# A change to a kernel

A Trainium2 kernel in Tile. Each change is traced through the code before it is run; then its result is given, and at the end why.

## The inputs

From the reference program:

~~~python
D_MODEL = 1024
BATCH = 1
SEQ = 512
DEPTH = 2
N_A_LAYERS = DEPTH // 2
N_B_LAYERS = DEPTH - N_A_LAYERS
CONV_WIDTH = 31
HEAD_DIM = 64
N_HEADS = D_MODEL // HEAD_DIM
N_KV_HEADS = N_HEADS // 4
GROUP = N_HEADS // N_KV_HEADS
WINDOW = 128
BLOCK = 128
N_BUCKETS = 32
MAX_DISTANCE = 128
D_FF = -(-8 * D_MODEL // (3 * 256)) * 256
EPS = 1e-6
NEG_INF = -1e30
kernel_name = "yoco_conformer_swa_sink_hybrid"
_drawn_inputs = setup_inputs
def setup_inputs(seed: int = 0) -> dict:
    key = jax.random.key(seed)
    ks = jax.random.split(key, 24)
    f32 = jnp.float32
    D, HD, KVD = D_MODEL, N_HEADS * HEAD_DIM, N_KV_HEADS * HEAD_DIM
    nrm = lambda k, shape, scale: jax.random.normal(k, shape, f32) * scale
    gain = lambda k, shape: 1.0 + 0.05 * jax.random.normal(k, shape, f32)
    return {
        "x": jax.random.normal(ks[0], (BATCH, SEQ, D), f32),
        "norm_mix": gain(ks[1], (DEPTH, D)),
        "norm_ffn": gain(ks[2], (DEPTH, D)),
        "conv_w_pw1": nrm(ks[3], (N_A_LAYERS, D, 2 * D), D ** -0.5),
        "conv_b_pw1": nrm(ks[4], (N_A_LAYERS, 2 * D), 0.02),
        "conv_w_dw": nrm(ks[5], (N_A_LAYERS, CONV_WIDTH, D), CONV_WIDTH ** -0.5),
        "conv_b_dw": nrm(ks[6], (N_A_LAYERS, D), 0.02),
        "conv_ln_g": gain(ks[7], (N_A_LAYERS, D)),
        "conv_ln_b": nrm(ks[8], (N_A_LAYERS, D), 0.02),
        "conv_w_pw2": nrm(ks[9], (N_A_LAYERS, D, D), D ** -0.5),
        "conv_b_pw2": nrm(ks[10], (N_A_LAYERS, D), 0.02),
        "norm_kv": gain(ks[11], (D,)),
        "w_kv": nrm(ks[12], (D, 2 * KVD), D ** -0.5),
        "w_q": nrm(ks[13], (N_B_LAYERS, D, HD), D ** -0.5),
        "w_o": nrm(ks[14], (N_B_LAYERS, HD, D), HD ** -0.5),
        "sinks": nrm(ks[15], (N_B_LAYERS, N_HEADS), 0.5),
        "rel_bias": nrm(ks[16], (N_BUCKETS, N_HEADS), 0.5),
        "ffn_w_up": nrm(ks[17], (DEPTH, D, 2 * D_FF), D ** -0.5),
        "ffn_w_down": nrm(ks[18], (DEPTH, D_FF, D), D_FF ** -0.5),
        "norm_final": gain(ks[19], (D,)),
    }
def setup_inputs(seed=0):
    import zlib
    import numpy as np
    out = dict(_drawn_inputs(seed))
    spreads = {}
    factors = {'conv_b_pw1': 3.659, 'conv_ln_b': 4.162, 'norm_kv': 4.739, 'sinks': 8.0}
    for name, (base, spread) in spreads.items():
        noise = np.random.default_rng([zlib.crc32(name.encode()), seed]).standard_normal(out[name].shape)
        drawn = base * np.exp(spread * noise) if base else spread * noise
        out[name] = __import__('jax').numpy.asarray(drawn.astype(out[name].dtype))
    for name, factor in factors.items():
        out[name] = (out[name] * factor).astype(out[name].dtype)
    return out
~~~

## The kernel

This version passes the check below. Parts that the changes do not touch are left out, as marked.

~~~python
from contextlib import ExitStack, nullcontext
import numpy as np
import concourse.bass as bass
import concourse.tile as tile
from concourse import mybir
from concourse.masks import make_identity
from concourse._compat import with_exitstack
F32 = mybir.dt.float32
F32R = mybir.dt.float32r
AF = mybir.ActivationFunctionType
ALU = mybir.AluOpType
PSUM = bass.MemoryType.PSUM
DRAM = bass.MemoryType.DRAM
P = 128
D = 1024
S = 512
FF = 2816
KT = D // P
FT = FF // P
TAPS = 31
PAD = TAPS - 1
NH = 16
HD = 64
NBLK = S // P
BAND = 2 * P
NBUCKET = 32
EPS = 1e-6
# ... lines 28 to 38 stand in the diff
_c = 0
for _n, _k in (("mix0", 8), ("mix1", 8), ("ffn0", 8), ("ffn1", 8), ("b1", 16), ("bdw", 8),
               ("lng", 8), ("lnb", 8), ("b2", 8), ("kv", 8), ("fin", 8)):
    PARAM_COLS[_n] = _c
    _c += _k
NPARAM = _c
def chunk_plan():
    plan = []
    def pw2():
        for g in range(2):
            for kp in range(KT // 2):
                plan.append(("pw2", kp, g))
    def ffn(layer, lo, hi):
        for pair in range(lo, hi):
            for half in range(2):
                for which in range(2):
                    plan.append(("up", layer, pair, half, which))
# ... lines 56 to 64 stand in the diff
    ffn(0, *HALVES0[1])
    for part in range(2):
        for half in range(2):
            plan.append(("kv", part, half))
    for g in range(2):
        for kp in range(KT // 2):
            plan.append(("q", kp, g))
    for part in range(2):
        for g in range(2):
            for kp in range(2):
                plan.append(("o", part * 2 + kp, g))
    ffn(1, *HALVES1[0])
# ... lines 77 to 83 stand in the diff
    q = w["w_q"][0][:, HEAD_COLS]
    o = w["w_o"][0][HEAD_COLS, :]
    for i, c in enumerate(CHUNKS):
        if c[0] == "pw1":
            t = w["conv_w_pw1"][0][:, c[1] * P:(c[1] + 1) * P].reshape(KT, P, P)
        elif c[0] in ("kv", "up"):
            if c[0] == "kv":
                src, half, col = w["w_kv"], c[2], c[1] * 256
            else:
                src, half, col = w["ffn_w_up"][c[1]], c[3], c[4] * FF + c[2] * 256
            t = src[half * 512:(half + 1) * 512, col:col + 256].reshape(4, P, 256)
        else:
            src = {"pw2": w["conv_w_pw2"][0], "q": q, "o": o}.get(c[0])
            if src is None:
                src = w["ffn_w_down"][c[1]]
            kp, g = c[-2], c[-1]
            t = src[kp * 256:(kp + 1) * 256, g * 512:(g + 1) * 512].reshape(2, P, 512)
        out[i].reshape(P, t.shape[0], t.shape[2])[...] = t.transpose(1, 0, 2)
    return out
def lay_params(w):
    vecs = {
        "mix0": w["norm_mix"][0], "mix1": w["norm_mix"][1],
        "ffn0": w["norm_ffn"][0], "ffn1": w["norm_ffn"][1],
        "b1": w["conv_b_pw1"][0], "bdw": w["conv_b_dw"][0],
        "lng": w["conv_ln_g"][0], "lnb": w["conv_ln_b"][0],
        "b2": w["conv_b_pw2"][0], "kv": w["norm_kv"], "fin": w["norm_final"],
    }
    return np.concatenate([vecs[n].reshape(-1, P) for n in PARAM_COLS]).T.copy()
def band_onehot():
    dist = np.arange(128)
    half = NBUCKET // 2
    ratio = np.log(np.maximum(dist, 1).astype(np.float32) / half) / np.float32(np.log(128 / half))
    large = np.minimum(half + (ratio * (NBUCKET - half)).astype(np.int32), NBUCKET - 1)
    bucket = np.where(dist < half, dist, large)
# ... lines 118 to 124 left out
def hybrid_trunk(ctx: ExitStack, tc: tile.TileContext, xT, W, prm_in, wdw_in, sinks, relb, onehot, outT):
    nc = tc.nc
    cpool = ctx.enter_context(tc.tile_pool(name="const", bufs=1))
    quads = ctx.enter_context(tc.tile_pool(name="quads", bufs=11))
    wpool = ctx.enter_context(tc.tile_pool(name="wts", bufs=3))
    tmp = ctx.enter_context(tc.tile_pool(name="tmp", bufs=5))
    small = ctx.enter_context(tc.tile_pool(name="small", bufs=4))
    ps = ctx.enter_context(tc.tile_pool(name="ps", bufs=8, space=PSUM))
    dpool = ctx.enter_context(tc.tile_pool(name="dram", bufs=1, space=DRAM))
    ctr = [0]
    def uid(s):
        ctr[0] += 1
        return f"{s}{ctr[0]}"
    def bank():
        return ps.tile([P, 512], F32, tag="bank", name=uid("bank"))
    def quad(dt=F32R):
        return quads.tile([P, 4, 512], dt, tag="quad", name=uid("quad"))
    def temp():
        return tmp.tile([P, 512], F32, tag="tmp", name=uid("tmp"))
    def f32(ap):
        return ap.bitcast(F32)
    stream = {"dma": 0, "split": 0, "use": 0}
    raws, splits = {}, {}
    DMA_AHEAD, SPLIT_AHEAD = 6, 2
    lo_engine = [nc.vector]
    def load(upto):
        while stream["dma"] < min(len(PLAN), upto):
            i = stream["dma"]
            r = wpool.tile([P, 1024], F32, tag="raw", name=uid("raw"), bufs=4)
            nc.sync.dma_start(r, W[CHUNK_AT[PLAN[i]]])
            raws[i] = r
            stream["dma"] += 1
    def advance():
        u = stream["use"]
        load(u + DMA_AHEAD)
        while stream["split"] < min(len(PLAN), u + SPLIT_AHEAD):
# ... lines 161 to 167 stand in the diff
            lo = wpool.tile([P, 1024], F32R, tag="wlo", name=uid("wlo"))
# ... lines 169 to 176 stand in the diff
                background.pop(0)
# ... lines 178 to 187 stand in the diff
        i = stream["use"]
# ... lines 189 to 198 stand in the diff
    class Act:
        def __init__(self, n, w=512):
            self.per = 2048 // w
            self.q = [tuple(quads.tile([P, self.per, w], F32R, tag="quad", name=uid("quad")) for _ in range(2))
                      for _ in range(-(-n // self.per))]
# ... lines 204 to 220 stand in the diff
    nc.gpsimd.memset(ones_c, 1.0)
    ones_m = cpool.tile([P, P], F32, tag="ones_m", name="ones_m")
    nc.gpsimd.memset(ones_m, 1.0)
    mean_m = cpool.tile([P, P], F32, tag="mean_m", name="mean_m")
    nc.gpsimd.memset(mean_m, 1.0 / D)
    mhalf = cpool.tile([P, 4], F32, tag="mhalf", name="mhalf")
    nc.gpsimd.memset(mhalf, -0.5)
    def col(name, i):
        c = PARAM_COLS[name] + i
# ... lines 230 to 246 stand in the diff
                self.eng.tensor_add(sq, self.acc, sq)
                self.acc = sq
        def step1(self):
            if self.stage:
# ... lines 251 to 259 stand in the diff
            nc.gpsimd.tensor_tensor(self.rs[:, 0:n], ms[:, 0:n], mhalf[:, 0:n], op=ALU.pow)
            self.diag = temp()[:, 0:self.w]
            nc.vector.tensor_mul(self.diag.rearrange("p (n q) -> p n q", n=n),
                                 ident.unsqueeze(1).to_broadcast([P, n, P]),
                                 self.rs[:, 0:n].unsqueeze(2).to_broadcast([P, n, P]))
        def step2(self):
            self.step1()
# ... lines 267 to 276 stand in the diff
        nc.scalar.mul(dst[0], src, g)
        nc.vector.scalar_tensor_tensor(dst[1], src, g, f32(dst[0]), op0=ALU.mult, op1=ALU.subtract)
    def split(dst, src):
        nc.scalar.copy(dst[0], src)
# ... lines 281 to 288 stand in the diff
            if ci == nk - 1:
# ... lines 290 to 297 stand in the diff
                on_step()
                on_step()
    def ffn_part(layer, part, xg, tok, rms, on_h=None):
        lo, hi = (HALVES0, HALVES1)[layer][part]
# ... lines 302 to 308 stand in the diff
                    order = [(k, m) for k in range(4) for m in range(2)]
                    if half == 1:
                        order = [(k, m) for m in range(2) for k in range(4)]
# ... lines 312 to 318 stand in the diff
            for m in range(2):
                t1, t2 = temp()[:, 0:w], temp()[:, 0:w]
                nc.vector.tensor_mul(t1, banks[m], rs_bc)
                nc.scalar.activation(t1, t1, AF.Silu)
                nc.vector.tensor_mul(t2, banks[2 + m], rs_bc)
# ... lines 324 to 330 stand in the diff
                t = h[g * 4 + m][:, tok]
                nc.vector.tensor_add(t, banks[m], t)
                if on_h is not None:
                    on_h(g * 4 + m)
    class Next:
        def __init__(self, gains, x=None, bc=None, tok=ALL):
            self.gains, self.tok = gains, tok
            self.x, self.rms = x, None
            self.bc = bc
        def on_h(self, i):
            if self.x is None:
                self.x = {self.gains[0]: Act(KT)}
            if self.rms is None:
                self.bc = new_bc() if self.bc is None else self.bc
                self.rms = Rms(self.bc, self.tok)
            g = self.gains[0]
            split_scaled(cut(self.x[g][i], self.tok), h[i][:, self.tok], col(g, i))
            self.rms.add(h[i][:, self.tok])
        def later(self):
            for g in self.gains[1:]:
                self.x[g] = Act(KT)
# ... lines 352 to 598 stand in the diff
        pw2(h0.z, n0)
        ffn_part(0, 0, x0["ffn0"], HALF[0], n0.rms)
        flush()
        n1 = Next(("ffn0",), x0, bc0, HALF[1])
        pw2(h1.z, n1)
        ffn_part(0, 0, x0["ffn0"], HALF[1], n1.rms)
    class Both:
        def step1(self):
            pass
        def step2(self):
            return bc0
    nxt = Next(("kv", "mix1"))
    with tc.tile_pool(name="attn", bufs=2) as at:
        bias = at.tile([P, NH, BAND], F32, tag="bias", name="bias", bufs=1)
        lhs = at.tile([NBUCKET + 1, NH], F32, tag="lhs", name="lhs", bufs=1)
        oh = at.tile([NBUCKET + 1, 3 * P], F32, tag="oh", name="oh", bufs=1)
        sk = at.tile([P, NH], F32, tag="sk", name="sk", bufs=1)
        nc.sync.dma_start(sk, sinks.to_broadcast([P, NH]))
        nc.sync.dma_start(lhs[0:NBUCKET, :], relb)
        nc.sync.dma_start(oh, onehot)
        nc.vector.memset(lhs[NBUCKET:NBUCKET + 1, :], NEG)
        pf = bank()
        nc.tensor.matmul(pf[0:NH, 0:3 * P], lhs, oh, start=True, stop=True)
        fs = at.tile([NH, 3 * P], F32, tag="fs", name="fs", bufs=1)
        nc.vector.tensor_copy(fs, pf[0:NH, 0:3 * P])
        fd = dpool.tile([P, NH, 3 * P], F32, tag="fd", name="fd")
        nc.sync.dma_start(fd.rearrange("q h k -> h q k"), fs.unsqueeze(1).to_broadcast([NH, P, 3 * P]))
        nc.sync.dma_start(bias, bass.AP(tensor=fd.tensor, offset=fd.offset + 127,
                                        ap=[[NH * 3 * P - 1, P], [3 * P, NH], [1, BAND]]))
        ffn_part(0, 1, x0["ffn0"], ALL, Both(), nxt.on_h)
        x, rms = nxt.x, nxt.rms
        background.append(nxt.later())
        rate[0] = 2
        xkv = x["kv"]
        kq = quads.tile([P, 2, 2, 512], F32R, tag="quad", name="kq")
        vq = quads.tile([P, 2, 4, 256], F32R, tag="quad", name="vq")
        kb = [bank() for _ in range(2)]
        for half in range(2):
            whi, wlo = get("kv", 0, half)
            for k in range(4):
                for m in range(2):
                    sl = slice(m * P, (m + 1) * P)
                    mm3(kb[m], (whi[:, k, sl], wlo[:, k, sl]), xkv[half * 4 + k],
                        half == 0 and k == 0, half == 1 and k == 3)
        rms.step1()
        vb = [bank() for _ in range(4)]
        for half in range(2):
            whi, wlo = get("kv", 1, half)
            for k in range(4):
                xh, xl = xkv[half * 4 + k]
                for n in range(4):
                    ts = slice(n * P, (n + 1) * P)
                    mm3(vb[n][:, 0:256], (xh[:, ts], xl[:, ts]), (whi[:, k, :], wlo[:, k, :]),
                        half == 0 and k == 0, half == 1 and k == 3)
            if half == 0:
                rs_bc = rms.step2()
                rs = rms.rs
                for m in range(2):
                    t = temp()
                    nc.vector.tensor_mul(t, kb[m], rs_bc)
                    split((kq[:, 0, m, :], kq[:, 1, m, :]), t)
        flush()
        rate[0] = 0
        for n in range(4):
            t = temp()
            nc.vector.tensor_scalar(t[:, 0:256], vb[n][:, 0:256], rs[:, n:n + 1], None, op0=ALU.mult)
            split((vq[:, 0, n, :], vq[:, 1, n, :]), t[:, 0:256])
        qs = [None, None]
        os_ = [None, None]
        def q_evac(g, banks):
            qs[g] = (quad(), quad())
            for m in range(4):
                t = temp()
                nc.vector.scalar_tensor_tensor(t, banks[m], HD ** -0.5, rs_bc, op0=ALU.mult, op1=ALU.mult)
                split((qs[g][0][:, m, :], qs[g][1][:, m, :]), t)
        def unit(gp, g, n):
            off = HD * g
            rows = slice(off, off + HD)
            qt = slice(n * P, (n + 1) * P)
            k0 = max(n - 1, 0) * P
            nk = 1 if n == 0 else 2
            w = nk * P
            head0 = gp * 8 + g * 4
            sc = at.tile([P, 4, BAND], F32, tag="sc", name=uid("sc"))
            m4 = small.tile([P, 4], F32, tag="m4", name=uid("m4"))
            for hp in range(2):
                pb = bank().rearrange("p (a b) -> p a b", a=2)
                for e in range(2):
# ... lines 687 to 689 left out
                    mm3(pb[:, e, :], (qh, ql), (kh, kl), True, True)
                for e in range(2):
                    j = hp * 2 + e
                    nc.vector.tensor_tensor_reduce(
                        sc[:, j, 0:w], pb[:, e, 0:w], bias[:, head0 + j, BAND - w:BAND],
                        op0=ALU.add, op1=ALU.max, scale=1.0, scalar=sk[:, head0 + j:head0 + j + 1],
                        accum_out=m4[:, j:j + 1])
            yield
            nm = small.tile([P, 4], F32, tag="nm", name=uid("nm"))
            nc.vector.tensor_scalar(nm, m4, -1.0, None, op0=ALU.mult)
            es = small.tile([P, 4], F32, tag="es", name=uid("es"))
            nc.vector.tensor_sub(es, sk[:, head0:head0 + 4], m4)
            nc.scalar.activation(es, es, AF.Exp)
            sm = small.tile([P, 4], F32, tag="sm", name=uid("sm"))
            for j in range(4):
                nc.scalar.activation(sc[:, j, 0:w], sc[:, j, 0:w], AF.Exp, bias=nm[:, j:j + 1],
# ... lines 706 to 708 left out
            for j in range(4):
                nc.gpsimd.tensor_scalar(sc[:, j, 0:w], sc[:, j, 0:w], sm[:, j:j + 1], 0.0,
                                        op0=ALU.mult, op1=ALU.add)
            yield
            pts = []
            for kb_ in range(nk):
                pt = bank()
                for j in range(4):
                    nc.tensor.transpose(pt[:, j * P:(j + 1) * P], sc[:, j, kb_ * P:(kb_ + 1) * P], ident)
                hi = at.tile([P, 512], F32R, tag="pth", name=uid("pth"), bufs=2)
                lo = at.tile([P, 512], F32R, tag="ptl", name=uid("ptl"), bufs=2)
                nc.scalar.copy(hi, pt)
                nc.vector.tensor_sub(lo, pt, f32(hi))
                pts.append((hi, lo))
            yield
            po = bank()
            for kb_ in range(nk):
                blk = k0 // P + kb_
                vs = slice(gp * P, (gp + 1) * P)
                mm3(po, (vq[:, 0, blk, vs], vq[:, 1, blk, vs]), pts[kb_], kb_ == 0, kb_ == nk - 1)
            src = po[rows, :].rearrange("p (j q) -> p j q", j=4)
            if os_[gp] is None:
                os_[gp] = (quad(), quad())
            nc.scalar.copy(os_[gp][0][rows, :, qt], src)
            nc.vector.tensor_sub(os_[gp][1][rows, :, qt], src, f32(os_[gp][0][rows, :, qt]))
            yield
        def pipeline(gp):
            units = [unit(gp, g, n) for n in range(NBLK) for g in range(2)]
            done = 0
            for t in range(len(units) + 3):
                for d in (3, 2, 1, 0):
                    if 0 <= t - d < len(units):
                        next(units[t - d])
                yield
        def drain(it):
            for _ in it:
                pass
        xq = x["mix1"]
        banks = [bank() for _ in range(4)]
        down_group([(("q", kp, 0), 2 * kp) for kp in range(4)], lambda kt: xq[kt], banks)
        q_evac(0, banks)
        p0 = pipeline(0)
        banks = [bank() for _ in range(4)]
        down_group([(("q", kp, 1), 2 * kp) for kp in range(4)], lambda kt: xq[kt], banks,
                   on_step=lambda: next(p0, None))
        q_evac(1, banks)
# ... lines 755 to 757 left out
        for part in range(2):
            for g in range(2):
                banks = [bank() for _ in range(4)]
                down_group([(("o", part * 2 + kp, g), 2 * kp) for kp in range(2)],
                           lambda kt: (os_[part][0][:, kt, :], os_[part][1][:, kt, :]), banks,
                           on_step=(lambda: next(p1, None)) if part == 0 else None)
                for m in range(4):
                    i = g * 4 + m
                    nc.vector.tensor_add(h[i], banks[m], h[i])
# ... lines 767 to 773 left out
    rs_bc = fin.step2()
# ... lines 775 to 782 left out
def kernel(**inputs):
# ... lines 784 to 797 left out
    args = [nc.dram_tensor(n, a.shape, mybir.dt.from_np(a.dtype), kind="ExternalInput").ap()
            for n, a in arrays.items()]
    args.append(nc.dram_tensor("out_0_dram", (KT, P, S), F32, kind="ExternalOutput").ap())
# ... lines 801 to 805 left out
~~~

## The check

Each version is built for the chip and then run in the instruction-level simulator with its race detector on. The run must end, and the outputs must be finite and agree with the reference within bounds. A version can fail by a data race, a semaphore race, a deadlock, NaN or inf, wrong values, a read of memory that it has not written, or a refusal by the build. The simulator fills memory that was never written with NaN and refuses most reads of bytes that still belong to an earlier tile. Tile gives a tile its slot at its first write; tiles of one tag take their slots in the order in which the code first writes them, while other ready work may be reordered; a deadlock over slots is found when the kernel is built. The race detector takes semaphore waits and drains, with what follows from them, as order. Queue order serves between TensorE's matmuls and transposes, except in the row-tile case below; on another engine it does not order a compute instruction's write after an earlier compute instruction's read, whatever the distance. It also counts as data races, when nothing orders them, two engines on one PSUM bank and 32-partition quadrant, reads included; two matmuls from different row tiles of one tiling mode into one bank and quadrant; and two Pool instructions in which different Q7 cores both read or both write the same 16 partitions, the cores being counted from each operand's start partition. A wait on an engine's compute instruction covers its earlier compute instructions. Most reads of SBUF or PSUM bytes last written under another tensor's name are refused, padding included.

## Change 1, to the kernel above

~~~diff
--- before.py
+++ after.py
@@ -28,11 +28,7 @@
 NEG = -1e30
 HALVES0 = ((0, 8), (8, 11))
 HALVES1 = ((0, 6), (6, 11))
-CONV0 = ((0, 14, 17),) * 6 + ((0, 12, 19), (16, 0, 15))
-FULL = {("pw1", ct) for ct in range(0, KT, 2)}
-CONV1 = ((0, 18, 13),) * 8
-RATE = 2.3
-DIAGS = 1
+N_POOL = (12, 18)
 Q_HEADS = [g * 8 + s * 4 + j for g in range(2) for j in range(4) for s in range(2)]
 HEAD_COLS = np.concatenate([np.arange(h * HD, (h + 1) * HD) for h in Q_HEADS])
 PARAM_COLS = {}
@@ -56,9 +52,6 @@
         for g in range(2):
             for kp in range(lo, hi):
                 plan.append(("down", layer, kp, g))
-    for ct in range(KT):
-        plan.append(("pw1", ct))
-        plan.append(("pw1", KT + ct))
     for _ in range(2):
         pw2()
         ffn(0, *HALVES0[0])
@@ -77,7 +70,8 @@
     ffn(1, *HALVES1[1])
     return plan
 PLAN = chunk_plan()
-CHUNKS = list(dict.fromkeys(PLAN))
+NATIVE = {i for i in range(PLAN.index(("up", 0, 0, 0, 0)))}
+CHUNKS = [("pw1", w * KT + ct) for ct in range(KT) for w in range(2)] + list(dict.fromkeys(PLAN))
 CHUNK_AT = {c: i for i, c in enumerate(CHUNKS)}
 def lay_weights(w):
     out = np.empty((len(CHUNKS), P, 1024), np.float32)
@@ -161,7 +155,7 @@
             i = stream["split"]
             r = raws.pop(i)
             stream["split"] += 1
-            if PLAN[i] in FULL:
+            if i in NATIVE:
                 splits[i] = (r, None)
                 continue
             hi = wpool.tile([P, 1024], F32R, tag="whi", name=uid("whi"))
@@ -169,8 +163,17 @@
             nc.scalar.copy(hi, r)
             lo_engine[0].tensor_sub(lo, r, f32(hi))
             splits[i] = (hi, lo)
-    background = []
-    rate = [0]
+    jobs, background, rate, seen = [], [], [0], [0]
+    def job(gen, n, g0, g1):
+        jobs.append([gen, n, g0, g1, 0])
+    def pace():
+        g = seen[0] = seen[0] + 1
+        for j in list(jobs):
+            while j[4] < j[1] * (g - j[2]) / (j[3] - j[2]):
+                j[4] += 1
+                if next(j[0], "end") == "end":
+                    jobs.remove(j)
+                    break
     def tick(n):
         while n > 0 and background:
             if next(background[0], "end") == "end":
@@ -178,10 +181,15 @@
             else:
                 n -= 1
     def flush():
+        for j in jobs:
+            for _ in j[0]:
+                pass
+        jobs.clear()
         tick(1 << 30)
     due = [0.0]
     def get(*key):
         advance()
+        pace()
         due[0] += rate[0]
         tick(int(due[0]))
         due[0] -= int(due[0])
@@ -189,10 +197,13 @@
         assert PLAN[i] == key, (PLAN[i], key)
         stream["use"] += 1
         hi, lo = splits.pop(i)
-        n = {"pw1": 8, "kv": 4, "up": 4}.get(key[0], 2)
+        n = {"kv": 4, "up": 4}.get(key[0], 2)
         sh = dict(a=n)
         return tuple(w and w.rearrange("p (a b) -> p a b", **sh) for w in (hi, lo))
     def mm3(out, w, x, start, stop):
+        if w[1] is None:
+            nc.tensor.matmul(out, w[0], x, start=start, stop=stop)
+            return
         nc.tensor.matmul(out, w[0], x[0], start=start, stop=False)
         nc.tensor.matmul(out, w[0], x[1], start=False, stop=False)
         nc.tensor.matmul(out, w[1], x[0], start=False, stop=stop)
@@ -204,17 +215,27 @@
         def __getitem__(self, i):
             a, b = self.q[i // self.per]
             return a[:, i % self.per, :], b[:, i % self.per, :]
-    h = [cpool.tile([P, 512], F32, tag=f"h{i}", name=f"h{i}") for i in range(KT)]
+    ALL = slice(0, S)
+    HALF = (slice(0, 256), slice(256, 512))
+    hT = cpool.tile([P, KT, S], F32, tag="h", name="h")
+    h = [hT[:, i, :] for i in range(KT)]
     prm = cpool.tile([P, NPARAM], F32, tag="prm", name="prm")
+    wdw = cpool.tile([P, KT, TAPS], F32, tag="wdw", name="wdw")
+    w1 = [quads.tile([P, 2, KT, P], F32, tag="quad", name=uid("w1")) for _ in range(KT)]
+    def load_x(tok):
+        for i in range(0, KT, 2):
+            nc.sync.dma_start(hT[:, i:i + 2, tok], xT[i:i + 2, :, tok].rearrange("k p s -> p k s"))
+    def load_w1(ct):
+        for w in range(2):
+            nc.sync.dma_start(w1[ct][:, w].rearrange("p a b -> p (a b)"), W[CHUNK_AT["pw1", w * KT + ct]])
+    load_x(HALF[0])
     nc.sync.dma_start(prm, prm_in)
-    nc.sync.dma_start(h[0], xT[0])
-    load(1)
-    for i in range(1, KT):
-        nc.sync.dma_start(h[i], xT[i])
-        if i == 3:
-            load(2)
-    wdw = cpool.tile([P, KT, TAPS], F32, tag="wdw", name="wdw")
+    load_w1(0)
     nc.sync.dma_start(wdw, wdw_in)
+    load_x(HALF[1])
+    load_w1(1)
+    for ct in range(2, KT):
+        load_w1(ct)
     ident = cpool.tile([P, P], F32, tag="ident", name="ident")
     make_identity(nc, ident)
     ones_c = cpool.tile([P, 1], F32, tag="ones_c", name="ones_c")
@@ -230,17 +251,26 @@
         return prm[:, c:c + 1]
     warm = small.tile([P, 4], F32, tag="warm", name="warm")
     nc.scalar.copy(warm, mhalf)
-    ALL = slice(0, S)
-    HALF = (slice(0, 256), slice(256, 512))
+    def sums(st, t, n, first, last):
+        for i in range(n):
+            nc.tensor.matmul(st[:, i:i + 1], t[:, i * P:(i + 1) * P], ones_c,
+                             start=first and i == 0, stop=last and i == n - 1)
     class Rms:
-        def __init__(self, bc, tok=ALL, eng=None):
+        def __init__(self, bc, tok=ALL, on_pe=False):
             self.acc = None
             self.bc, self.tok, self.w = bc, tok, tok.stop - tok.start
-            self.eng = eng or nc.gpsimd
+            self.eng = nc.gpsimd
+            self.on_pe, self.st, self.n = on_pe, None, 0
             self.stage = 0
         def add(self, t):
             sq = temp()[:, 0:self.w]
             nc.scalar.square(sq, t)
+            if self.on_pe:
+                if self.st is None:
+                    self.st = bank()
+                sums(self.st, sq, self.w // P, self.n == 0, self.n == KT - 1)
+                self.n += 1
+                return
             if self.acc is None:
                 self.acc = sq
             else:
@@ -251,9 +281,10 @@
                 return
             self.stage = 1
             n = self.w // P
-            st = bank()
-            for i in range(n):
-                nc.tensor.matmul(st[:, i:i + 1], self.acc[:, i * P:(i + 1) * P], ones_c, start=True, stop=True)
+            st = self.st
+            if st is None:
+                st = bank()
+                sums(st, self.acc, n, True, True)
             ms = small.tile([P, 4], F32, tag="ms", name=uid("ms"))
             nc.vector.tensor_scalar(ms[:, 0:n], st[:, 0:n], 1.0 / D, EPS, op0=ALU.mult, op1=ALU.add)
             self.rs = small.tile([P, 4], F32, tag="rs", name=uid("rs"))
@@ -267,10 +298,13 @@
             if self.stage == 2:
                 return self.bc[:, self.tok]
             self.stage = 2
+            nc.scalar.copy(self.bc[:, self.tok], self.spread())
+            return self.bc[:, self.tok]
+        def spread(self):
+            self.step1()
             pb = bank()[:, 0:self.w]
             nc.tensor.matmul(pb, ones_m, self.diag, start=True, stop=True)
-            nc.scalar.copy(self.bc[:, self.tok], pb)
-            return self.bc[:, self.tok]
+            return pb
     def new_bc():
         return tmp.tile([P, 512], F32, tag="rsbc", name=uid("rsbc"), bufs=2)
     def split_scaled(dst, src, g):
@@ -281,8 +315,17 @@
         nc.vector.tensor_sub(dst[1], src, f32(dst[0]))
     def cut(pair, tok):
         return pair[0][:, tok], pair[1][:, tok]
+    def accs(w):
+        if w == 512:
+            return [bank() for _ in range(4)]
+        return [b[:, e * w:(e + 1) * w] for b in (bank(), bank()) for e in range(2)]
+    def opens(m, w):
+        return w == 512 or m % 2 == 0
+    def closes(m, w):
+        return w == 512 or m % 2 == 1
     def down_group(keys, act_of, banks, on_step=None):
         nk = len(keys)
+        w = banks[0].shape[-1]
         for ci, (key, kts) in enumerate(keys):
             whi, wlo = get(*key)
             order = [(k, m) for k in range(2) for m in range(4)]
@@ -290,8 +333,8 @@
                 order = [(k, m) for m in range(4) for k in range(2)]
             for k, m in order:
                 sl = slice(m * P, (m + 1) * P)
-                mm3(banks[m], (whi[:, k, sl], wlo[:, k, sl]), act_of(kts + k),
-                    ci == 0 and k == 0, ci == nk - 1 and k == 1)
+                mm3(banks[m], (whi[:, k, sl], wlo and wlo[:, k, sl]), act_of(kts + k),
+                    ci == 0 and k == 0 and opens(m, w), ci == nk - 1 and k == 1 and closes(m, w))
                 if on_step is not None and ci < nk - 1 and m == 3:
                     on_step()
             if on_step is not None and ci == nk - 1:
@@ -302,7 +345,7 @@
         w = tok.stop - tok.start
         hid = Act(2 * (hi - lo), w)
         for pair in range(lo, hi):
-            banks = [bank()[:, 0:w] for _ in range(4)]
+            banks = accs(w)
             for half in range(2):
                 for which in range(2):
                     whi, wlo = get("up", layer, pair, half, which)
@@ -312,7 +355,7 @@
                     for k, m in order:
                         sl = slice(m * P, (m + 1) * P)
                         mm3(banks[which * 2 + m], (whi[:, k, sl], wlo[:, k, sl]), cut(xg[half * 4 + k], tok),
-                            half == 0 and k == 0, half == 1 and k == 3)
+                            half == 0 and k == 0 and opens(m, w), half == 1 and k == 3 and closes(m, w))
                     if half == 0 and which == 1:
                         rms.step1()
             rs_bc = rms.step2()
@@ -324,7 +367,7 @@
                 nc.gpsimd.tensor_mul(t2, t1, t2)
                 split(hid[2 * (pair - lo) + m], t2)
         for g in range(2):
-            banks = [bank()[:, 0:w] for _ in range(4)]
+            banks = accs(w)
             down_group([(("down", layer, kp, g), 2 * (kp - lo)) for kp in range(lo, hi)],
                        lambda kt: hid[kt], banks)
             for m in range(4):
@@ -352,247 +395,140 @@
                 for i in range(KT):
                     split_scaled(self.x[g][i], h[i], col(g, i))
                     yield
-    r0 = Rms(new_bc())
-    xr = Act(KT)
     xg = [q[:, i, :] for q in (quad(F32), quad(F32)) for i in range(4)]
-    for i in range(KT):
-        nc.vector.tensor_scalar(xg[i], h[i], col("mix0", i), None, op0=ALU.mult)
-        split(xr[i], xg[i])
-        if i == 0:
-            advance()
-    for i in range(KT):
-        r0.add(h[i])
+    inv_m = cpool.tile([P, P], F32, tag="inv_m", name="inv_m")
+    nc.gpsimd.memset(inv_m, 1.0 / D)
+    W2 = 256
+    def norm_in(hf):
+        tok = HALF[hf]
+        rms = Rms(None, tok, on_pe=True)
+        for i in range(KT):
+            rms.add(h[i][:, tok])
+        pb = rms.spread()
+        for i in range(KT):
+            nc.vector.scalar_tensor_tensor(xg[i][:, tok], h[i][:, tok], col("mix0", i), pb,
+                                           op0=ALU.mult, op1=ALU.mult)
     with tc.tile_pool(name="conv", bufs=2) as cv:
-        a_pad = []
-        def pw1(ct):
-            pa, pg = bank(), bank()
-            def project(out, w, tok):
+        a_pad = [cv.tile([P, PAD + S], F32, tag=f"apad{ct}", name=uid("apad"), bufs=1) for ct in range(KT)]
+        for a in a_pad:
+            nc.gpsimd.memset(a[:, 0:PAD], 0.0)
+        def pw1(hf, ct):
+            tok = HALF[hf]
+            pb = bank()
+            for w in range(2):
                 for k in range(KT):
-                    if w[1] is None:
-                        nc.tensor.matmul(out[:, tok], w[0][:, k, :], xg[k][:, tok], start=k == 0, stop=k == KT - 1)
+                    last = nc.tensor.matmul(pb[:, w * W2:(w + 1) * W2], w1[ct][:, w, k, :], xg[k][:, tok],
+                                            start=k == 0, stop=k == KT - 1)
+            sig = temp()[:, 0:W2]
+            nc.scalar.activation(sig, pb[:, W2:2 * W2], AF.Sigmoid, bias=col("b1", KT + ct))
+            nc.vector.scalar_tensor_tensor(a_pad[ct][:, PAD + tok.start:PAD + tok.stop], pb[:, 0:W2], col("b1", ct),
+                                           sig, op0=ALU.add, op1=ALU.mult)
+            return last
+        class Half:
+            def __init__(self, hf, after=()):
+                self.hf, self.after, self.last = hf, after, ()
+                self.y = quads.tile([P, KT, W2], F32, tag="quad", name=uid("y"))
+            def taps(self, ct):
+                n_pool = N_POOL[self.hf]
+                a = a_pad[ct][:, self.hf * W2:(self.hf + 1) * W2 + PAD]
+                yt = self.y[:, ct, :]
+                def tap(j):
+                    return wdw[:, ct, j:j + 1]
+                nd = TAPS - n_pool
+                c = bank()[:, 0:W2]
+                acc, pi = None, 0
+                for i in range(nd):
+                    while pi * nd < n_pool * (i + 1):
+                        j = nd + pi
+                        pr = cv.tile([P, W2], F32, tag="pr", name=uid("pr"), bufs=8)
+                        on_act = nc.scalar.mul(pr, a[:, j:j + W2], tap(j))
+                        if acc is not None:
+                            nc.gpsimd.tensor_add(pr, acc, pr)
+                        acc = pr
+                        pi += 1
+                    src = a[:, i:i + W2]
+                    if i == 0:
+                        nc.vector.tensor_scalar(c, src, tap(i), col("bdw", ct), op0=ALU.mult, op1=ALU.add)
                     else:
-                        mm3(out[:, tok], (w[0][:, k, :], w[1][:, k, :]), cut(xr[k], tok), k == 0, k == KT - 1)
-            if ct < KT - 1:
-                project(pa, get("pw1", ct), ALL)
-                project(pg, get("pw1", KT + ct), ALL)
-                flush()
-                gate(ct, pa, pg, ALL)
-            else:
-                wa, wg = get("pw1", ct), get("pw1", KT + ct)
-                flush()
-                for tok in HALF:
-                    qa, qg = (pa, pg) if tok.start == 0 else (bank(), bank())
-                    project(qa, wa, tok)
-                    project(qg, wg, tok)
-                    gate(ct, qa, qg, tok)
-                    if tok.start == 0:
+                        on_dve = nc.vector.scalar_tensor_tensor(yt if i == nd - 1 else c, src, tap(i), c,
+                                                       op0=ALU.mult, op1=ALU.add)
+                    yield
+                on_pool = nc.gpsimd.tensor_add(yt, yt, acc)
+                self.last = on_act.ins, on_dve.ins, on_pool.ins
+            def conv(self):
+                for p in range(0, KT, 2):
+                    pair = [self.taps(p), self.taps(p + 1)]
+                    while pair:
+                        with ExitStack() as st:
+                            for ins in self.after:
+                                st.enter_context(tc.issue_after(ins))
+                            pair = [g for g in pair if next(g, "end") != "end"]
                         yield
-        def gate(ct, pa, pg, tok):
-            w = tok.stop - tok.start
-            if tok.start == 0:
-                a = cv.tile([P, PAD + S], F32, tag=f"apad{ct}", name=uid("apad"), bufs=1)
-                nc.gpsimd.memset(a[:, 0:PAD], 0.0)
-                a_pad.append(a)
-            a = a_pad[ct][:, PAD + tok.start:PAD + tok.stop]
-            sig, ta = temp()[:, 0:w], temp()[:, 0:w]
-            rs_bc = r0.step2()[:, tok]
-            nc.vector.tensor_mul(sig, pg[:, tok], rs_bc)
-            nc.vector.tensor_mul(ta, pa[:, tok], rs_bc)
-            nc.scalar.activation(sig, sig, AF.Sigmoid, bias=col("b1", KT + ct))
-            nc.vector.scalar_tensor_tensor(a, ta, col("b1", ct), sig, op0=ALU.add, op1=ALU.mult)
-        dwhi = cv.tile([P, KT * TAPS], F32R, tag="dwhi", name="dwhi", bufs=1)
-        dwlo = cv.tile([P, KT * TAPS], F32R, tag="dwlo", name="dwlo", bufs=1)
-        neg_mean = cpool.tile([P, P], F32, tag="neg_mean", name="neg_mean")
-        nc.gpsimd.memset(neg_mean, -1.0 / P)
-        split((dwhi, dwlo), wdw.rearrange("p a b -> p (a b)"))
-        last_dg = [quads.tile([P, CONV0[KT - 1][0], P], F32R, tag="quad", name=uid("dgq")) for _ in range(2)]
-        def prebuild():
-            n = CONV0[KT - 1][0]
-            for j in range(0, n, 4):
-                w = min(4, n - j)
-                i = (KT - 1) * TAPS + j
-                for dst, src in zip(last_dg, (dwhi, dwlo)):
-                    nc.vector.tensor_mul(dst[:, j:j + w, :], ident.unsqueeze(1).to_broadcast([P, w, P]),
-                                         f32(src[:, i:i + w]).unsqueeze(2).to_broadcast([P, w, P]))
-        def diag(ct, j):
-            if ct == KT - 1:
-                return [q[:, j, :] for q in last_dg]
-            pair = []
-            for nm, src in (("dhi", dwhi), ("dlo", dwlo)):
-                t = cv.tile([P, P], F32R, tag=nm, name=uid(nm), bufs=DIAGS)
-                i = ct * TAPS + j
-                nc.scalar.mul(t, ident, f32(src[:, i:i + 1]))
-                pair.append(t)
-            return pair
-        W2 = 256
-        class Conv:
-            def __init__(self, ct, hf, n_pe, n_pool, n_dve):
-                assert n_pe + n_pool + n_dve == TAPS
-                self.a = a_pad[ct][:, hf * W2:(hf + 1) * W2 + PAD]
-                self.ct, self.n_pe, self.n_pool = ct, n_pe, n_pool
-            def tap(self, j):
-                return wdw[:, self.ct, j:j + 1]
-            def main(self, shift, after):
-                a, n_pool = self.a, self.n_pool
-                taps_d = list(range(self.n_pe + n_pool, TAPS))
-                nd = len(taps_d)
-                self.c = [cv.tile([P, W2], F32, tag=f"c{e}", name=uid("c")) for e in range(2)]
-                self.acc, pi = None, 0
-                for i, j in enumerate(taps_d):
-                    if after is not None and i < 2:
-                        ctx2 = tc.issue_after(after)
-                    else:
-                        ctx2 = nullcontext()
-                    while pi * nd < n_pool * (i + 1):
-                        jp = self.n_pe + pi
-                        pr = cv.tile([P, W2], F32, tag="pr", name=uid("pr"), bufs=4)
-                        nc.scalar.mul(pr, a[:, jp:jp + W2], self.tap(jp))
-                        if self.acc is not None:
-                            nc.gpsimd.tensor_add(pr, self.acc, pr)
-                        self.acc = pr
-                        pi += 1
-                    src, ci = a[:, j:j + W2], self.c[i % 2]
-                    with ctx2:
-                        if i == 0:
-                            nc.vector.tensor_scalar(ci, src, self.tap(j), col("bdw", self.ct),
-                                                    op0=ALU.mult, op1=ALU.add)
-                        elif i == 1 and shift is None:
-                            nc.vector.tensor_scalar(ci, src, self.tap(j), None, op0=ALU.mult)
-                        else:
-                            nc.vector.scalar_tensor_tensor(ci, src, self.tap(j), shift if i == 1 else ci,
-                                                           op0=ALU.mult, op1=ALU.add)
-                    if i == 0 and self.n_pe:
-                        self.ax = [cv.tile([P, PAD + W2], F32R, tag=f"a{e}", name=uid("ax"), bufs=1) for e in range(2)]
-                        split(self.ax, a)
-                        self.dg = [diag(self.ct, k) for k in range(self.n_pe)]
-                    yield
-            def finish(self, yt):
-                c, acc = self.c, self.acc
-                if self.n_pe:
-                    pc = bank()[:, 0:W2]
-                    for j in range(self.n_pe):
-                        mm3(pc, self.dg[j], cut(self.ax, slice(j, j + W2)), j == 0, j == self.n_pe - 1)
-                    nc.vector.tensor_add(c[0], c[0], c[1])
-                    if acc is not None:
-                        nc.vector.tensor_add(c[0], acc, c[0])
-                    nc.vector.tensor_add(yt, pc, c[0])
+            def norm(self, split_z):
+                pm = bank()[:, 0:W2]
+                for ct in range(KT):
+                    nc.tensor.matmul(pm, inv_m, self.y[:, ct, :], start=ct == 0, stop=ct == KT - 1)
+                yield
+                rms = Rms(None, HALF[self.hf], on_pe=True)
+                for ct in range(KT):
+                    yt = self.y[:, ct, :]
+                    nc.vector.tensor_sub(yt, yt, pm)
+                    rms.add(yt)
+                    if ct % 2:
+                        yield
+                rms.step1()
+                yield
+                pb = rms.spread()
+                if split_z:
+                    zz = Act(KT, W2)
+                    self.z = [zz[i] for i in range(KT)]
                 else:
-                    nc.gpsimd.tensor_add(c[0], c[0], acc)
-                    nc.gpsimd.tensor_add(yt, c[0], c[1])
-        class Half:
-            def __init__(self, hf, after=None):
-                self.hf, self.after = hf, after
-                self.y = quads.tile([P, KT, W2], F32, tag="quad", name=uid("y"))
-                self.sum = self.sqsum = self.shift = None
-            def accumulate(self, name, acc, t, eng):
-                if acc is None:
-                    return t
-                r = cv.tile([P, W2], F32, tag=name, name=uid(name))
-                eng.tensor_add(r, acc, t)
-                return r
-            def main(self, ct, counts):
-                self.cv = Conv(ct, self.hf, *counts)
-                yield from self.cv.main(self.shift, self.after)
-            def finish(self, ct):
-                yt = self.y[:, ct, :]
-                self.cv.finish(yt)
-                if ct == 0:
-                    return
-                if ct == 1:
-                    y0 = self.y[:, 0, :]
-                    pm = bank()[:, 0:W2]
-                    nc.tensor.matmul(pm, neg_mean, y0, start=True, stop=True)
-                    self.shift = cv.tile([P, W2], F32, tag="shift", name=uid("shift"), bufs=1)
-                    nc.scalar.copy(self.shift, pm)
-                    nc.vector.tensor_add(y0, y0, self.shift)
-                    nc.vector.tensor_add(yt, yt, self.shift)
-                    self.sum = y0
-                    self.sqsum = cv.tile([P, W2], F32, tag="sqsum", name=uid("sqsum"))
-                    nc.scalar.square(self.sqsum, y0)
-                sq = temp()[:, 0:W2]
-                nc.scalar.square(sq, yt)
-                last = ct == KT - 1
-                self.sum = self.accumulate("ysum", self.sum, yt, nc.vector if last else nc.gpsimd)
-                self.sqsum = self.accumulate("sqsum", self.sqsum, sq, nc.vector)
-            def norm(self):
-                bg = self.hf > 0
-                st = bank()
-                for n in range(2):
-                    for e, src in enumerate((self.sum, self.sqsum)):
-                        c = 2 * e + n
-                        nc.tensor.matmul(st[:, c:c + 1], src[:, n * P:(n + 1) * P], ones_c, start=True, stop=True)
-                mv = small.tile([P, 4], F32, tag="mv", name=uid("mv"))
-                nc.vector.tensor_scalar(mv, st[:, 0:4], 1.0 / D, None, op0=ALU.mult)
-                m2 = small.tile([P, 2], F32, tag="m2", name=uid("m2"))
-                nc.vector.tensor_mul(m2, mv[:, 0:2], mv[:, 0:2])
-                var = small.tile([P, 2], F32, tag="var", name=uid("var"))
-                nc.vector.scalar_tensor_tensor(var, mv[:, 2:4], EPS, m2, op0=ALU.add, op1=ALU.subtract)
-                if bg:
-                    yield
-                rr = small.tile([P, 4], F32, tag="rr", name=uid("rr"))
-                nc.gpsimd.tensor_tensor(rr[:, 0:2], var, mhalf[:, 0:2], op=ALU.pow)
-                nc.vector.tensor_mul(rr[:, 2:4], mv[:, 0:2], rr[:, 0:2])
-                if bg:
-                    yield
-                dg = temp()
-                nc.vector.tensor_mul(dg.rearrange("p (n q) -> p n q", n=4),
-                                     ident.unsqueeze(1).to_broadcast([P, 4, P]),
-                                     rr.unsqueeze(2).to_broadcast([P, 4, P]))
-                if bg:
-                    yield
-                pb = bank()
-                nc.tensor.matmul(pb, ones_m, dg, start=True, stop=True)
-                if bg:
-                    yield
-                self.z = z = Act(KT, 256)
+                    zz = quads.tile([P, KT, W2], F32, tag="quad", name=uid("z"))
+                    self.z = [zz[:, i, :] for i in range(KT)]
                 for i in range(KT):
-                    t = temp()[:, 0:256]
-                    nc.vector.tensor_mul(t, self.y[:, i, :], pb[:, 0:256])
-                    sub = nc.vector.tensor_sub(t, t, pb[:, 256:512])
-                    if i == 3:
-                        self.gate_ins = sub
+                    t = temp()[:, 0:W2] if split_z else self.z[i]
+                    nc.vector.tensor_mul(t, self.y[:, i, :], pb)
                     nc.scalar.activation(t, t, AF.Silu, scale=col("lng", i), bias=col("lnb", i))
-                    split(z[i], t)
+                    if split_z:
+                        split(self.z[i], t)
                     yield
         def pw2(z, nxt):
             for g in range(2):
-                banks = [bank()[:, 0:256] for _ in range(4)]
+                banks = accs(W2)
                 down_group([(("pw2", kp, g), 2 * kp) for kp in range(KT // 2)], lambda kt: z[kt], banks)
                 for m in range(4):
                     i = g * 4 + m
                     t = h[i][:, nxt.tok]
                     nc.vector.scalar_tensor_tensor(t, banks[m], col("b2", i), t, op0=ALU.add, op1=ALU.add)
                     nxt.on_h(i)
+        norm_in(0)
         h0 = Half(0)
-        rate[0] = 7
+        n_first = (KT // 2) * (TAPS - N_POOL[0] + 1)
+        pw1(0, 0)
+        pw1(0, 1)
+        norm_in(1)
+        job(h0.conv(), n_first, 0, 13)
+        for ct in range(2, KT):
+            pw1(0, ct)
+            pace()
+        ln = h0.norm(False)
         for ct in range(KT):
-            if ct > 0:
-                background.append(h0.main(ct - 1, CONV0[ct - 1]))
-            steps = pw1(ct)
-            next(steps, None)
-            if ct > 0:
-                h0.finish(ct - 1)
-            if ct == 1:
-                prebuild()
-        rate[0] = 0
-        last = h0.main(KT - 1, CONV0[KT - 1])
-        next(last)
-        next(steps, None)
-        nc.scalar.activation(warm, a_pad[KT - 1][:, PAD + S - 4:], AF.Silu)
-        for _ in last:
+            last = pw1(1, ct).ins
+            pace()
+            if ct == KT - 3:
+                flush()
+                with tc.issue_after(last):
+                    next(ln)
+            elif ct == KT - 2:
+                with tc.issue_after(last):
+                    for _ in range(5):
+                        next(ln)
+        for _ in ln:
             pass
-        h0.finish(KT - 1)
-        for _ in h0.norm():
-            pass
-        h1 = Half(1, h0.gate_ins.ins)
-        def second():
-            for ct in range(KT):
-                yield from h1.main(ct, CONV1[ct])
-                h1.finish(ct)
-                yield
-            yield from h1.norm()
-        background.append(second())
-        rate[0] = RATE
+        h1 = Half(1, h0.last)
+        base = seen[0]
+        job(h1.conv(), (KT // 2) * (TAPS - N_POOL[1] + 1), base, base + 46)
+        job(h1.norm(True), 15, base + 46, base + 56)
         x0 = {"ffn0": Act(KT)}
         bc0 = new_bc()
         n0 = Next(("ffn0",), x0, bc0, HALF[0])
~~~

### Trace

**Step 1. Hunks in order.**
- Constants: CONV0, FULL, CONV1, RATE and DIAGS go; N_POOL = (12, 18) arrives.
- Plan: pw1 leaves PLAN. NATIVE holds the indices before the first `up`. CHUNKS lists pw1 first.
- Stream: `job`, `pace` and `flush` over `jobs`; mm3 gains a one-matmul branch.
- Loads: one `hT` tile, eight `w1` tiles in tag "quad", halves of x.
- Rms: `on_pe`, `sums`, `spread`; the `eng` argument goes.
- `accs`, `opens`, `closes`: two 256-column accumulators per bank.
- Convolution: all taps on DVE (accumulator in PSUM) or ACT plus Pool; layernorm through `inv_m`; a new driver.

**Step 2. Chunks and weights.** CHUNKS pairs ("pw1", ct) with ("pw1", 8+ct), and `lay_weights` fills both as [P, 8, 128]. `w1[ct][:, w]`, flattened, is [P, 1024], matching W[i]. PLAN now opens with 8 pw2 chunks, so NATIVE = {0..7}. Those use `splits[i] = (r, None)`, and h0's `z` is plain F32 (`norm(False)`), so `matmul(out, w[0], x)` is F32 by F32. The second pw2 pass starts at 8+32+16 = 56, is split, and meets `norm(True)` pairs. Each branch gets its own kind of operand.

**Step 3. Could raw tiles deadlock?** The first `get` writes DMAs 0..5 into 4 slots; DMA 4 needs the matmuls of chunk 0, which come later in the code. Those need only DMA 0, z and a bank, none of which depends on DMA 4. All x and w1 DMAs precede it on the sync queue. The wait is one way.

**Step 4. Two accumulators in a bank.** For w = 256, banks 0 and 1 share one bank, 2 and 3 another. In down_group the first chunk runs k=0, m=0..3: m=0 has start=True and clears the whole bank's bits; m=1 has start=False and overwrites on clear bits; then both add. No second start comes. In ffn_part half 0, order (0,0), (0,1), … gives the same for each `which`. In half 1 m is outer, and stop falls on m=1. The Trainium skill's PSUM page names exactly this idiom, first_mm only on the first matmul in the bank with disjoint columns. With w = 512 both predicates are true, as formerly.

pw1 puts two groups in a bank, but w=1's start comes after w=0's last matmul. That clears bits, not data, and nothing accumulates into w=0 again. ACT reads columns 256..511 and DVE columns 0..255; DVE reads `sig`, which ACT writes, so the two are ordered.

**Step 5. `sums`.** With on_pe, add 0 column 0 starts and column 1 overwrites on clear bits; adds 1..7 accumulate; the last add's column 1 stops. `self.n` goes 0..7 against KT-1 = 7. The ordinary path with n = 4 starts only on column 0, which is enough. DVE reads `st` only after all eight.

**Step 6. Taps.** Half 0: nd = 19. The while at i=0 gives pi=1 (0<12, 19≥12); at i=18, 19·pi < 228 ends at pi=12, so j = 19..30. Half 1: nd = 13, ending at pi=18, j = 13..30. All 31 taps appear once. Slices: half 0 takes columns 0..285, half 1 256..541. Pad 0..29 is memset; tokens 0..255 land in 30..285. Every read is of written bytes.

`c` is PSUM fp32; each DVE instruction has one PSUM input (c) and SBUF src. Pool touches only pr, acc and yt, all SBUF, all from partition 0. `on_act`, `on_dve` and `on_pool` are bound by the end.

**Step 7. Pacing.** Half 0: each pair yields 19 times plus a final round, 20·4 = 80 = n_first. After pw1(0,2), g=1 runs 7 rounds, on pair (0,1) only; g=4 reaches 25, inside pair (2,3); at g=6 the count is 37 and all of half 0's a_pad is written. Pair (4,5) starts after 40. At ct=5 of the second loop g=12, and `flush` drains before `next(ln)` reads y. Half 1: 14·4 = 56 rounds by base+46; gets are 8+32+16 = 56. Norm's steps begin at base+47: 1+4+1+8 yields and an end make 15. Work is complete at base+46, so norm never precedes its y; `flush` drains in list order anyway.

**Step 8. Quad slots (11).** Eight w1, two xg and h0.y make 11. Does h0.z, a twelfth, arrive while w1 lives? The one `next` at ct=5 stops at the mean and the five at ct=6 stop after `step1()`; z is first written after pw1(1,7), when all w1 reads are behind. Later x0 4, h1.y 1, hid Act(16,256) 4 and h1.z 2 make 11 exactly, with h0.y and h0.z dead. It fits without a cycle.

**Step 9. Other slots.** Banks: two c, two accs, plus pm, st or pb, below 8. Temps: during pw2 acc and sq; in norm sq or diag; below 5. pr: one running acc per generator plus one fresh, below 8. The conv pool loses c0/c1, ysum, sqsum, ax and diagonals and gains 4 pr buffers, so it shrinks.

**Step 10. issue_after cycles.** h1's instructions follow h0.last, traced earlier. `ln` follows pw1(1,5) and pw1(1,6), both earlier, and pw1(1,7) is traced after. Every edge points forward in code order; the `yield` sits outside the ExitStack, so no context leaks.

**Step 11. Norm arithmetic.** `inv_m` gives the mean in each partition; yt minus pm is squared; step1 applies 1/D, EPS and pow −0.5; `ones_m` spreads rs per token; Silu takes lng and lnb. norm_in applies rs before pw1, so the gate no longer needs rs_bc. Values agree algebraically. norm_in(1) writes xg columns 256..511 while pw1(0,·) reads 0..255.

**Step 12. Removed names.** `ALL` and `HALF` move ahead of use; `neg_mean`, `r0` and `xr` have no printed reader left. Whether the left-out `fin` lines pass `eng` is not printed and is not judged.

**Step 13. Weighing.** No fault was found. The riskiest access is the second accumulator in a shared bank with start=False, closed by `opens(m, w)` under the k-outer order of the first chunk; next is the exact fit of 11 quads, closed by z's first write following pw1(1,7). The forecast is a pass, with the unseen `fin` call and scheduling tightness as the remaining doubt.

Verdict before the run: it passes the check (chance of passing: 82 in 100).

### Result

The version passed the check. It also gave the right result on a Trainium2 chip.

## Why change 1 passed

A near version read memory that it had not written, or went out of bounds:

~~~text
RuntimeError: Attempt to read data for sbuf tensor quad9_127 (id: 23) accessed memory that's uninitialized
~~~

From that version to this one:

~~~diff
--- before.py
+++ after.py
@@ -505,4 +505,11 @@
         h0 = Half(0)
         n_first = (KT // 2) * (TAPS - N_POOL[0] + 1)
+        pw1(0, 0)
+        pw1(0, 1)
+        norm_in(1)
+        job(h0.conv(), n_first, 0, 13)
+        for ct in range(2, KT):
+            pw1(0, ct)
+            pace()
         ln = h0.norm(False)
         for ct in range(KT):
~~~

The place most easily broken is write-before-read in the two-half driver. `pw1(hf, ct)` reads `xg[k][:, tok]`, and only `norm_in(hf)` writes that half. `norm_in(0)` covers columns 0..255 and `norm_in(1)` columns 256..511, so the `norm_in(1)` call keeps `pw1(1, ct)` right.

The near version lacks that call, the `pw1(0, ...)` calls and the convolution job. The message names `quad9_127`. By the printed code `uid` counts eight `w1` names first, so the next name, `quad9`, is the first tile of `xg` (the suffix is not explained). The first `xg` tile therefore lacks columns 256..511 there, and the refused read is likely the matmul of `pw1(1, 0)`.

Two more reads would lack a writer in that version: `self.y` in `h0.norm`, written before it only by `h0.conv()`, and `a_pad` columns 30..285, written only by `pw1(0, ct)`; h1's taps read columns from 256 on. Neither is shown by the run, which stops earlier.

In the passing version `flush()` at `ct == KT - 3` finishes `h0.conv()` before the first `next(ln)` reads y. The deciding rule, that most reads of never-written memory are refused, comes from the check and the message.

The trace in hindsight. The forecast was right. Steps 6, 7 and 11 decided it: all `a_pad` columns have a writer, `flush` ends h0's taps before `next(ln)`, and `norm_in(1)` fills `xg` columns 256..511. Step 11 named that write only to compare it with the reads of `pw1(0,·)`, and did not set it against the reads of `pw1(1, ct)`, where the near version likely failed.

One detail of step 6 is inexact, without harm: the first tap, `nc.vector.tensor_scalar(c, src, tap(i), col("bdw", ct), ...)`, writes `c` and has no PSUM input, so each DVE tap has at most one. 

Recounts agree: 80 and 56 rounds, 15 norm steps, 11 quads at both peaks, second pw2 pass at chunk 56. Step 12 left the unprinted `fin` lines unjudged; the result settles that doubt and the slot tightness.

To carry over. When a change cuts a stage into token halves, list for each half which call writes the columns of every shared buffer, and check that this call stands before the first reader of that half, deferred generator jobs included.
